# A change to a kernel

A Trainium2 kernel in raw Bass. Each change is traced through the code before it is run; then its result is given, and at the end why.

## The inputs

From the reference program:

~~~python
D_MODEL = 1024
BATCH = 1
SEQ = 512
DEPTH = 2
N_MEM = 256
D_MIX = D_MODEL
D_DIFF = D_MIX // 2
N_DIFF_HEADS = 4
DIFF_V_DIM = D_DIFF // N_DIFF_HEADS
DIFF_QK_DIM = DIFF_V_DIM // 2
ROPE_DIM = DIFF_QK_DIM // 4
ROPE_THETA = 500000.0
D_GMLP = D_MIX - D_DIFF
N_GMLP_GROUPS = 4
GMLP_GROUP_DIM = D_GMLP // N_GMLP_GROUPS
CHUNK = 128
Q_BLOCK = 128
N_CROSS_HEADS = 4
CROSS_HEAD_DIM = D_MODEL // N_CROSS_HEADS
D_FF = ((8 * D_MODEL // 3 + 255) // 256) * 256
D_IN = 3 * D_DIFF + 2 * D_GMLP
NORM_EPS = 1e-6
NEG_INF = -1e30
kernel_name = 'hybrid_diffattn_gmlp_macaron'
_drawn_inputs = setup_inputs
def setup_inputs(seed: int = 0) -> dict:
    key = jax.random.key(seed)
    ks = jax.random.split(key, 32)
    f32 = jnp.float32
    def nrm(k, shape, fan_in):
        return jax.random.normal(k, shape, f32) * (fan_in ** -0.5)
    def gain(k, shape):
        return 1.0 + 0.02 * jax.random.normal(k, shape, f32)
    L = DEPTH
    return {
        'x': jax.random.normal(ks[0], (BATCH, SEQ, D_MODEL), f32),
        'mem': jax.random.normal(ks[1], (BATCH, N_MEM, D_MODEL), f32),
        'positions': jnp.broadcast_to(jnp.arange(SEQ, dtype=jnp.int32)[None, :], (BATCH, SEQ)),
        'ffn1_norm': gain(ks[2], (L, D_MODEL)),
        'ffn1_wgu': nrm(ks[3], (L, D_MODEL, 2 * D_FF), D_MODEL),
        'ffn1_wd': nrm(ks[4], (L, D_FF, D_MODEL), D_FF),
        'mix_norm': gain(ks[5], (L, D_MODEL)),
        'w_in': nrm(ks[6], (L, D_MODEL, D_IN), D_MODEL),
        'lam_q1': 0.1 * jax.random.normal(ks[7], (L, DIFF_QK_DIM), f32),
        'lam_k1': 0.1 * jax.random.normal(ks[8], (L, DIFF_QK_DIM), f32),
        'lam_q2': 0.1 * jax.random.normal(ks[9], (L, DIFF_QK_DIM), f32),
        'lam_k2': 0.1 * jax.random.normal(ks[10], (L, DIFF_QK_DIM), f32),
        'subln': gain(ks[11], (L, DIFF_V_DIM)),
        'gmlp_ln_g': gain(ks[12], (L, N_GMLP_GROUPS, GMLP_GROUP_DIM)),
        'gmlp_ln_b': 0.02 * jax.random.normal(ks[13], (L, N_GMLP_GROUPS, GMLP_GROUP_DIM), f32),
        'gmlp_ws': nrm(ks[14], (L, N_GMLP_GROUPS, CHUNK, CHUNK), CHUNK),
        'gmlp_bs': gain(ks[15], (L, N_GMLP_GROUPS, CHUNK)),
        'w_out': nrm(ks[16], (L, D_MIX, D_MODEL), D_MIX),
        'cross_norm': gain(ks[17], (L, D_MODEL)),
        'mem_norm': gain(ks[18], (L, D_MODEL)),
        'cross_wq': nrm(ks[19], (L, D_MODEL, D_MODEL), D_MODEL),
        'cross_wkv': nrm(ks[20], (L, D_MODEL, 2 * D_MODEL), D_MODEL),
        'cross_wo': nrm(ks[21], (L, D_MODEL, D_MODEL), D_MODEL),
        'ffn2_norm': gain(ks[22], (L, D_MODEL)),
        'ffn2_wgu': nrm(ks[23], (L, D_MODEL, 2 * D_FF), D_MODEL),
        'ffn2_wd': nrm(ks[24], (L, D_FF, D_MODEL), D_FF),
        'final_norm': gain(ks[25], (D_MODEL,)),
    }
def setup_inputs(seed=0):
    import zlib
    import numpy as np
    out = dict(_drawn_inputs(seed))
    spreads = {}
    factors = {'ffn1_norm': 4.313,
     'lam_q2': 5.189,
     'subln': 4.606,
     'gmlp_ln_g': 8.0,
     'gmlp_ln_b': 8.0,
     'gmlp_bs': 5.954,
     'cross_norm': 8.0,
     'mem_norm': 8.0,
     'ffn2_norm': 6.488,
     'final_norm': 2.816}
    for name, (base, spread) in spreads.items():
        noise = np.random.default_rng([zlib.crc32(name.encode()), seed]).standard_normal(out[name].shape)
        drawn = base * np.exp(spread * noise) if base else spread * noise
        out[name] = __import__('jax').numpy.asarray(drawn.astype(out[name].dtype))
    for name, factor in factors.items():
        out[name] = (out[name] * factor).astype(out[name].dtype)
    return out
~~~

## The kernel

This version passes the check below. Parts that the changes do not touch are left out, as marked.

~~~python
import math
from contextlib import ExitStack
import numpy as np
import concourse.bass as bass
from concourse import mybir
P = 128
D = 1024
S = 512
M = 256
LAYERS = 2
FF = 2816
KT = D // P
# ... lines 13 to 22 left out
UP1 = 0
GV = UP1 + 20
# ... lines 25 to 32 left out
CO = WQ + 4
UP2 = CO + 4
UNITS = UP2 + 20
# ... lines 36 to 42 left out
CHUNKS = 8
# ... lines 44 to 46 left out
def chunk_tiles(c):
    return [2 * c, 2 * c + 1] if c < 2 else [3 * c - 2, 3 * c - 1, 3 * c]
def chunk_of(t):
    return t // 2 if t < 4 else 2 + (t - 4) // 3
def ffn_order():
    order = [("N", 0), ("N", 1), ("N", 2), ("N", 3), ("DA", 0), ("DB", 0), ("S", 0), ("DA", 1), ("S", 1),
             ("DB", 1), ("DA", 2), ("S", 2), ("S", 3), ("DB", 2), ("S", 4), ("S", 5)]
    for c in range(2, CHUNKS - 1):
        q = 3 * c
        order += [("S", q), ("DA", c + 1), ("S", q + 1), ("DB", c + 1), ("S", q + 2)]
    return [unit for unit in order if unit[0] != "S" or unit[1] < FAST]
FFN_ORDER = ffn_order()
FFN_AT = {name: n for n, name in enumerate(name for name in FFN_ORDER if name[0] != "S")}
assert len(FFN_AT) == FFN_UNITS == GV - UP1 == UNITS - UP2 and len(FFN_ORDER) == FFN_UNITS + FAST
# ... lines 61 to 71 left out
def gap_ends(n, gap):
    c, gaps = gap_products(n)
    return c, [m for m, t in gaps[gap] if t == len(chunk_tiles(c)) - 1]
def macaron_kernel(nc, x, mem, positions, ffn1_norm, ffn1_wgu, ffn1_wd, mix_norm, w_in,
# ... lines 76 to 86 left out
    with ctx:
        def sem(name):
            return ctx.enter_context(nc.semaphore(name))
        top = [16512]
        def sb(name, shape, dt=f32, at=None):
            size = 4 * int(np.prod(shape[1:]))
            size += -size % 32
            if at is None:
                at = top[0]
                top[0] += size
            return nc.alloc_sbuf_tensor_at(name, shape, dt, offset=at)
# ... lines 98 to 124 left out
        crs = sb("crs", [P, ST])
        lam_s = sb("lam_s", [P, 2, LAYERS])
# ... lines 127 to 132 stand in the diff
        hn_at = top[0]
        hn_hi = sb("hn_hi", [P, KT, S], f32r)
# ... lines 135 to 160 left out
        wn_hi = sb("wn_hi", [P, 1536], f32r, sh + 32 * K1)
        wn_lo = sb("wn_lo", [P, 1536], f32r, sh + 38 * K1)
        hid_hi = sb("hid_hi", [P, 5, S], f32r, sh + 44 * K1)
        hid_lo = sb("hid_lo", [P, 5, S], f32r, sh + 54 * K1)
# ... lines 165 to 234 left out
        w_split = sem("w_split")
# ... lines 236 to 281 left out
        n_scaled = sem("n_scaled")
        n_read = sem("n_read")
# ... lines 284 to 289 stand in the diff
        hid_ready = sem("hid_ready")
        small_loaded = sem("small_loaded")
# ... lines 292 to 354 left out
        def unit_no(L, u, i=0, per=2):
            return L * UNITS + u + per * i
        def used(L, u, i=0, per=2):
            return unit_no(L, u, i, per) + 3
# ... lines 359 to 372 left out
        def d_no(F, c, m):
            return (F * CHUNKS + c) * KT + m + 1
        def d_read_no(F, c, m):
            return (F * (CHUNKS - 1) + c) * KT + m + 1
        def wn_no(F, n):
            return F * 16 + n
        def wn_rounded_no(F, n):
            return F * 32 + n
        def down_bank(c, m):
            if c in (0, CHUNKS - 1):
                return 4 * (c > 0) + m % 4
# ... lines 384 to 388 left out
        def piece(w, spare, c, p):
            tiles = len(chunk_tiles(c))
            if (c, p) == (0, 3):
                return spare[:, 4, :].rearrange("p (t c) -> p t c", c=256)
            a = quarter_at(p, tiles)
            return w[:, a:a + tiles * 256].rearrange("p (t c) -> p t c", c=256)
        def raw_quarter(u, p, tiles):
            b = (p % 2) * 256
            return raw[:, u % 2, 0:tiles * 512].rearrange("p (t c) -> p t c", c=512)[:, :, b:b + 256]
        def unit_half(w, half):
            return w[:, 0, :].rearrange("p (g c) -> p g c", g=2)[:, :, half * 512:(half + 1) * 512]
        def unit_quarter(w, n):
            return w[:, 0, :].rearrange("p (g c) -> p g c", g=2)[:, :, n * 256:(n + 1) * 256]
        def n3_half(w, half):
            return w.rearrange("p (g c) -> p g c", g=2)[:, :, half * 512:(half + 1) * 512]
        block = ctx.enter_context(nc.Block())
        @block.sync
        def _(sp):
            def load(L, u, i, per, parts):
                assert len(parts) == 2
                sp.wait_ge(w_split, unit_no(L, u, i, per) + 1)
# ... lines 410 to 420 left out
            def load_down(L, u, tiles, half, wd):
                sp.wait_ge(w_split, unit_no(L, u) + 1)
                n = len(tiles)
                dst = raw[:, u % 2, 0:n * 512].rearrange("p (t c) -> p t c", c=512)
                for a, b in ((0, n - 1), (n - 1, n)):
                    src = wd[L, (tiles[0] + a) * P:(tiles[0] + b) * P, half * 512:(half + 1) * 512]
                    sp.dma_start(dst[:, a:b, :], src.rearrange("(t p) c -> p t c", p=P)).then_inc(w_loaded[u % 2], 16)
            def ffn_loads(L, up, wgu, wd):
                F = 2 * L + (up == UP2)
                for kind, i in FFN_ORDER:
                    if kind == "S":
                        if i < 2:
                            sp.wait_ge(w_used, used(L, up + 1))
# ... lines 434 to 440 left out
                    u = up + FFN_AT[kind, i]
# ... lines 442 to 447 left out
                    else:
                        load_down(L, u, chunk_tiles(i), "DA DB".split().index(kind), wd)
# ... lines 450 to 461 left out
            for L in range(0, LAYERS):
                ffn_loads(L, UP1, ffn1_wgu, ffn1_wd)
# ... lines 464 to 472 left out
                ffn_loads(L, UP2, ffn2_wgu, ffn2_wd)
# ... lines 474 to 481 left out
        def _(pool):
# ... lines 483 to 496 left out
            def add_square(sq_no, before, m2):
                pool.wait_ge(sq_ready, sq_no)
                pool.wait_ge(sum_ready, before)
                pool.tensor_tensor(out=sumsq[:, :], in0=sumsq[:, :], in1=tmp[:, m2, :], op=ALU.add)\
# ... lines 501 to 505 left out
            def stage_sums(L, stage, stats_before):
# ... lines 507 to 510 left out
                clear_sum(0)
# ... lines 512 to 519 stand in the diff
                pool.affine_select(out=wsr[:, :, :], in_=wsr[:, :, :], compare_op=ALU.is_ge, fill=0.0,
                                   base=0, pattern=[[0, HEADS], [-1, P]], channel_multiplier=1)\
# ... lines 522 to 535 left out
                        .then_inc(rh_ready, 1)
                stage_sums(L, 1, 2)
# ... lines 538 to 543 stand in the diff
        def _(act):
            def load_gains(dst, src):
# ... lines 546 to 557 left out
            def round_unit(L, u, i=0, per=2):
                n = unit_no(L, u, i, per)
# ... lines 560 to 563 left out
            def round_tile(no, m, gcol):
                act.wait_ge(h_ready, no)
                act.activation(hn_hi[:, slice(m, m + 1), :], h[:, slice(m, m + 1), :], ACT.Copy,
                               scale=gains[:, slice(gcol, gcol + 1)]).then_inc(hn_rounded, 1)
# ... lines 568 to 574 left out
            def round_masks():
                act.wait_ge(setup_pool, 6)
                act.wait_ge(setup_dve, 1)
                up, down = slice(0, 64), slice(64, P)
                act.activation(mask_r[up, 0, :], rb[up, 0:P], ACT.Copy)
                act.activation(mask_r[down, 0, :], rb[down, P:2 * P], ACT.Copy)
                act.activation(mask_r[up, 1, :], rb[up, 2 * P:3 * P], ACT.Copy)
                act.activation(mask_r[down, 1, :], rb[down, 0:P], ACT.Copy)
                act.activation(pick_r[up, 0, up], ident[up, up], ACT.Copy)
                act.activation(pick_r[down, 0, up], ident[down, down], ACT.Copy)
                act.activation(pick_r[up, 1, down], ident[up, up], ACT.Copy)
# ... lines 586 to 630 left out
            def ffn(L, f, up, stage, rb_no, gain, next_gain, next_unit):
                F = 2 * L + f
                base = unit_no(L, up)
                at_first = (L, f) == (0, 0)
                def wait_raw(kind, i):
                    u = up + FFN_AT[kind, i]
                    act.wait_ge(w_loaded[u % 2], 32 * (L * (UNITS // 2) + u // 2 + 1))
                    return u
                def pair_scaled(k):
                    if k >= 2:
                        act.wait_ge(t_made, F * 12 + 3 * (k - 1))
                    for b in range(2):
                        last = act.activation(tb[:, k % 2, b, :], h[:, k + 4 * b, :], ACT.Copy,
                                              scale=gains[:, gain + k + 4 * b:gain + k + 4 * b + 1])
# ... lines 645 to 654 left out
                def whole_hid(i):
                    act.wait_ge(n_read, whole_no(F, i))
                    act.activation(hid_hi[:, hid_slot(i), :], Gn[:, :], ACT.Copy).then_inc(hid_rounded, 1)
# ... lines 658 to 660 left out
                def fast_hid(q):
                    act.wait_ge(fast_prod, fast_no(F, q))
                    act.wait_ge(d_done, d_no(F, chunk_of(fast_tile(q) - 5) if q else 0, KT - 1))
                    act.activation(hid_hi[:, hid_slot(fast_tile(q)), :], G[:, q % 2, :], ACT.Copy).then_inc(hid_rounded, 1)
# ... lines 665 to 704 left out
                def third_round(half):
                    u = wait_raw("N", 3)
                    act.activation(n3_half(n3_hi, half), n3_half(raw[:, u % 2, :], half), ACT.Copy).then_inc(wn_rounded, 1)
                def down_round(c, p):
                    u = wait_raw("DA" if p < 2 else "DB", c)
                    if c == 1:
                        act.wait_ge(d_done, d_no(F, 0, 2 * p + 1) if p < 3 else d_no(F, 1, 1))
                    elif c and p < 2:
# ... lines 713 to 720 stand in the diff
                def first_pairs():
                    pair_scaled(0)
# ... lines 723 to 799 left out
                down_round(CHUNKS - 1, 0)
                u = wait_raw("DB", CHUNKS - 1)
# ... lines 802 to 804 left out
                down_round(CHUNKS - 1, 1)
                fast_hid(FAST - 1)
                def round_next(n):
                    u = next_unit + n
# ... lines 809 to 828 left out
            for L in range(0, LAYERS):
                ffn(L, 0, UP1, 0, L * 3 + 1, L * KT + G_FFN1, G_MIX, GV)
# ... lines 831 to 879 left out
                def gelu_gu(half):
                    act.wait_ge(gu_scaled, L * 2 + half + 1)
# ... lines 882 to 902 left out
                def round_mg(half):
                    act.wait_ge(mem_turned, L * 2 + half + 1)
                    for n in range(4):
                        m = 4 * half + n
                        act.activation(mg_hi[:, m, :], ps[:, 4 + n // 2, (n % 2) * M:(n % 2 + 1) * M], ACT.Copy,
                                       scale=gains[:, slice(L * KT + G_MEM + m, L * KT + G_MEM + m + 1)]).then_inc(mg_rounded, 1)
# ... lines 909 to 1026 left out
            for t in (0, 2):
                for c in range(2):
                    act.activation(o_sb[:, t, c * 512:(c + 1) * 512], ps[:, FIN_BANK[t] + c, :],
                                   ACT.Copy, scale=rtok[:, t:t + 1]).then_inc(fin_ready, 1)
        @block.vector
        def _(dve):
            def split_unit(L, u, i=0, per=2):
                s = u % 2
                dve.wait_ge(w_rounded, unit_no(L, u, i, per) + 1)
                z = 2048
                dve.tensor_tensor(out=w_lo[:, s, 0:z], in0=raw[:, s, 0:z], in1=w_hi[:, s, 0:z].bitcast(f32),
                                  op=ALU.subtract).then_inc(w_split, 1)
            def split_half(L, u, half):
                s = u % 2
                if half == 0:
                    dve.wait_ge(w_rounded, unit_no(L, u) + 1)
# ... lines 1043 to 1046 left out
                if half == 1:
                    last.then_inc(w_split, 1)
            def add_tile(products, m, bank, factor):
                dve.wait_ge(w_used, products)
                dve.scalar_tensor_tensor(out=h[:, slice(m, m + 1), :], in0=ps[:, bank:bank + 1, :], scalar=factor,
                                         in1=h[:, slice(m, m + 1), :], op0=ALU.mult, op1=ALU.add).then_inc(h_ready, 1)
            def low_tile(no, m, gcol):
                dve.wait_ge(hn_rounded, no)
                dve.scalar_tensor_tensor(out=hn_lo[:, slice(m, m + 1), :], in0=h[:, slice(m, m + 1), :],
                                         scalar=gains[:, slice(gcol, gcol + 1)],
                                         in1=hn_hi[:, slice(m, m + 1), :].bitcast(f32),
                                         op0=ALU.mult, op1=ALU.subtract).then_inc(hn_ready, 1)
# ... lines 1059 to 1068 left out
            dve.memset(msh[:, :], 0.0).then_inc(w_split, 2)
# ... lines 1070 to 1090 left out
            dve.tensor_tensor(out=unit_half(w_lo, 0), in0=unit_half(raw, 0), in1=unit_half(w_hi, 0).bitcast(f32),
                              op=ALU.subtract).then_inc(half_split, 1)
# ... lines 1093 to 1097 left out
            dve.tensor_tensor(out=unit_half(w_lo, 1), in0=unit_half(raw, 1), in1=unit_half(w_hi, 1).bitcast(f32),
                              op=ALU.subtract).then_inc(w_split, 1)
# ... lines 1100 to 1102 left out
            dve.tensor_scalar(msq[:, :], xsq[:, :], 1.0 / D, EPS, ALU.mult, ALU.add).then_inc(ms_ready, 1)
# ... lines 1104 to 1110 left out
            dve.tensor_reduce(lam_s[:, :, :], lam_pr[:, :, :, :], AX.X, ALU.add).then_inc(lam_sums_ready, 1)
            split_unit(0, 1)
            def angles():
# ... lines 1114 to 1128 left out
                dve.tensor_scalar(ang[:, 2, :, :], ang[:, 2, :, :], -1.0, math.pi / 2, ALU.mult, ALU.add)\
                   .then_inc(angles_ready, 1)
            angles()
            def head_gains():
# ... lines 1133 to 1136 left out
                setup(dve.tensor_tensor(out=neg_lam[:, :], in0=lam_s[:, 1, :], in1=lam_s[:, 0, :], op=ALU.subtract))
                for l in range(LAYERS):
                    setup(dve.tensor_scalar(neg_lam[:, l:l + 1], neg_lam[:, l:l + 1], -(0.8 - 0.6 * math.exp(-0.3 * l)),
                                            None, ALU.add))
            def ffn(L, f, up, stage, stat_no, next_gain, next_unit):
                F = 2 * L + f
                base = unit_no(L, up)
                final = (L, f) == (LAYERS - 1, 1)
                def pair_made(k):
# ... lines 1146 to 1149 left out
                    dve.tensor_tensor(out=t[0], in0=b[0], in1=b[1], op=ALU.subtract)
                    dve.tensor_tensor(out=t[2], in0=b[1], in1=b[3], op=ALU.subtract).then_inc(t_made, 1)
                    dve.wait_ge(t_made, no + 1)
                    dve.tensor_tensor(out=t[1], in0=t[2], in1=b[0], op=ALU.subtract).then_inc(t_made, 1)
                    dve.wait_ge(t_made, no + 2)
                    dve.tensor_tensor(out=t[3], in0=t[1], in1=b[2], op=ALU.add).then_inc(t_made, 1)
                def pair_low(k):
                    dve.wait_ge(t_rounded, F * 4 + k + 1)
                    dve.tensor_tensor(out=t_lo[:, k, :, :], in0=t_raw[:, k, :, :], in1=t_hi[:, k, :, :].bitcast(f32),
                                      op=ALU.subtract).then_inc(t_ready, 1)
                def slot_low(n, kind, i, slot, size):
                    u = up + FFN_AT[kind, i]
                    dve.wait_ge(w_rounded, base + n)
                    dve.tensor_tensor(out=w_lo[:, slot, 0:size], in0=raw[:, u % 2, 0:size],
                                      in1=w_hi[:, slot, 0:size].bitcast(f32), op=ALU.subtract).then_inc(w_split, 1)
# ... lines 1165 to 1181 left out
                def hid_low(t, src):
                    dve.wait_ge(hid_rounded, hid_no(F, t))
                    b = hid_slot(t)
                    dve.tensor_tensor(out=hid_lo[:, b, :], in0=src, in1=hid_hi[:, b, :].bitcast(f32), op=ALU.subtract)\
# ... lines 1186 to 1190 left out
                def gate0(q):
                    dve.wait_ge(y_copied, fast_no(F, q))
                    dve.tensor_tensor(out=G[:, q % 2, 0:HS], in0=ps[:, pair(q), 0:HS], in1=G[:, q % 2, 0:HS], op=ALU.add)\
# ... lines 1194 to 1198 left out
                def up1(q):
                    dve.wait_ge(first_product, step_no(F, q, 3))
                    dve.wait_ge(c_copied, fast_no(F, q))
                    dve.tensor_tensor(out=U[:, q % 2, HS:S], in0=ps[:, pair(q) + 1, 0:HS], in1=U[:, q % 2, HS:S],
                                      op=ALU.subtract).then_inc(u1_read, 1)
# ... lines 1204 to 1207 left out
                def up0(q):
                    dve.wait_ge(second_product, step_no(F, q, 3))
                    dve.wait_ge(b_copied, fast_no(F, q))
                    dve.tensor_tensor(out=U[:, q % 2, 0:HS], in0=ps[:, pair(q) + 1, 0:HS], in1=U[:, q % 2, 0:HS],
                                      op=ALU.subtract).then_inc(u0_read, 1)
# ... lines 1213 to 1221 left out
                def form_sums(q):
# ... lines 1223 to 1227 left out
                    dve.tensor_tensor(out=sums[:, 1:3, :], in0=sraw[q % 2][:, 512:1536].rearrange("p (a c) -> p a c", c=512),
                                      in1=a21.unsqueeze(1).to_broadcast([P, 2, 512]), op=ALU.add)\
                       .then_inc(form_summed, 1)
                    dve.wait_ge(form_summed, no + 1)
                    dve.tensor_tensor(out=sums[:, 3, :], in0=sums[:, 1, :], in1=a11, op=ALU.add).then_inc(form_summed, 1)
                    dve.wait_ge(form_summed, no + 2)
                    dve.tensor_tensor(out=sums[:, 0, :], in0=sums[:, 3, :], in1=a12, op=ALU.add).then_inc(form_summed, 1)
                def first_plain(q):
                    dve.wait_ge(first_rounded, 2 * (fast_no(F, q) - 1) + 1)
                    dve.tensor_tensor(out=form_lo[:, 0:1024], in0=sraw[q % 2][:, 1024:2048],
                                      in1=form_hi[:, 0:1024].bitcast(f32), op=ALU.subtract).then_inc(first_forms, 1)
                def first_sums(q):
                    dve.wait_ge(first_rounded, 2 * fast_no(F, q))
                    dve.tensor_tensor(out=form_lo[:, 1024:2048], in0=sums[:, 2:4, :].rearrange("p a c -> p (a c)"),
                                      in1=form_hi[:, 1024:2048].bitcast(f32), op=ALU.subtract).then_inc(first_forms, 1)
                def second_plain(q):
                    dve.wait_ge(second_rounded, 2 * (fast_no(F, q) - 1) + 1)
                    dve.tensor_tensor(out=more_lo[:, q % 2, 1024:1536], in0=sraw[q % 2][:, 512:1024],
                                      in1=more_hi[:, q % 2, 1024:1536].bitcast(f32), op=ALU.subtract).then_inc(s_split, 1)
                def second_sums(q):
                    dve.wait_ge(second_rounded, 2 * fast_no(F, q))
                    dve.tensor_tensor(out=more_lo[:, q % 2, 0:1024], in0=sums[:, 0:2, :].rearrange("p a c -> p (a c)"),
                                      in1=more_hi[:, q % 2, 0:1024].bitcast(f32), op=ALU.subtract).then_inc(second_forms, 1)
                def third_split(half):
                    u = up + FFN_AT["N", 3]
                    dve.wait_ge(wn_rounded, wn_rounded_no(F, 1 + half))
# ... lines 1254 to 1265 stand in the diff
                        dve.wait_ge(d_read, d_read_no(F, c - 1, m))
                    dve.scalar_tensor_tensor(out=h[:, m, :], in0=ps[:, down_bank(c, m), :], scalar=0.5, in1=h[:, m, :],
                                             op0=ALU.mult, op1=ALU.add).then_inc(d_read, 1)
# ... lines 1269 to 1272 left out
                def add_last(m):
                    dve.wait_ge(d_done, d_no(F, CHUNKS - 1, m))
                    dve.wait_ge(d_read, d_read_no(F, CHUNKS - 2, m))
                    dve.scalar_tensor_tensor(out=h[:, m, :], in0=ps[:, down_bank(CHUNKS - 1, m), :], scalar=0.5,
                                             in1=h[:, m, :], op0=ALU.mult, op1=ALU.add).then_inc(h_ready, 1)
# ... lines 1278 to 1287 left out
                if at_first:
# ... lines 1289 to 1292 left out
                    slot_low(3, "N", 2, 0, 2048)
                    whole_low(0)
# ... lines 1295 to 1313 stand in the diff
                    whole_low(2)
                    first_plain(0)
# ... lines 1316 to 1324 left out
                    add_part(0, 4)
                    second_sums(0)
# ... lines 1327 to 1335 stand in the diff
                    whole_gate(0)
                    third_split(0)
                    whole_scale(0)
                    whole_product(0)
# ... lines 1340 to 1357 stand in the diff
                    whole_low(2)
                    first_plain(0)
# ... lines 1360 to 1365 left out
                    add_part(0, 1)
                    second_sums(0)
# ... lines 1368 to 1376 stand in the diff
                for n in range(FAST):
                    c, r = gap_products(n)[0], (n - 4) % 3 if n >= 4 else None
                    if n == 0 and not at_first:
                        form_sums(1)
# ... lines 1381 to 1388 stand in the diff
                        add_gap(n - 1, 2)
# ... lines 1390 to 1399 left out
                    if n == 0:
                        second_plain(1)
# ... lines 1402 to 1414 stand in the diff
                        fast_scale(n - 1)
                    else:
                        up1(n - 1)
# ... lines 1418 to 1435 stand in the diff
                hid_low(fast_tile(FAST - 2), G[:, FAST % 2, :])
                add_gap(FAST - 1, 2)
# ... lines 1438 to 1444 stand in the diff
                                  op=ALU.subtract)
                gate1(FAST - 1)
                up0(FAST - 1)
# ... lines 1448 to 1454 stand in the diff
                    if final:
# ... lines 1456 to 1468 left out
                    add_last(m)
                after_add(0)
                after_add(1)
                add_last(4)
                split_unit(L, next_unit)
                for m in range(5, KT):
                    add_last(m)
                    after_add(m - 3)
                if f == 0:
                    split_unit(L, next_unit + 1)
                for m in range(KT - 3, KT):
                    after_add(m)
                if f == 1:
                    split_unit(L, next_unit + 1)
            for L in range(0, LAYERS):
# ... lines 1484 to 1488 left out
                ffn(L, 0, UP1, 0, L * 4 + 1, G_MIX, GV)
# ... lines 1490 to 1503 left out
                dve.tensor_scalar(vareps[:, :, :], mv[:, :, :, 1], EPS, None, ALU.add).then_inc(var_ready, 1)
                dve.wait_ge(mem_sq_ready, L * 2 + 2)
                dve.tensor_scalar(mss[:, 1, :], mss[:, 0, :], 1.0 / D, EPS, ALU.mult, ALU.add).then_inc(mem_ms_ready, 1)
                split_unit(L, KK)
                dve.wait_ge(rstd_ready, L + 1)
                for t in range(ST):
                    for g in range(HEADS):
                        last = dve.tensor_scalar(k_tok[:, t, g * P:(g + 1) * P], k_tok[:, t, g * P:(g + 1) * P],
                                                 mv[:, t, g, 0:1], rstd[:, t, g:g + 1], ALU.subtract, ALU.mult)
                    link(last)
                    link(dve.tensor_tensor(out=k_tok[:, t, :], in0=k_tok[:, t, :], in1=ln_g[:, :], op=ALU.mult))
                    dve.tensor_tensor(out=k_tok[:, t, :], in0=k_tok[:, t, :], in1=ln_b[:, :], op=ALU.add)\
                       .then_inc(vn_final, 1)
                for t in range(ST):
                    dve.wait_ge(vn_rounded, L * 4 + t + 1)
                    dve.tensor_tensor(out=gm_lo[:, :, t * P:(t + 1) * P],
                                      in0=k_tok[:, t, :].rearrange("p (g c) -> p g c", c=P),
                                      in1=gm_hi[:, :, t * P:(t + 1) * P].bitcast(f32), op=ALU.subtract)\
# ... lines 1522 to 1527 left out
                def rotate(n, tok):
# ... lines 1529 to 1536 left out
                    dve.tensor_tensor(out=part[:, :, 0:HALF], in0=a[:, :, 0:HALF], in1=b[:, :, HALF:], op=ALU.subtract)
                    dve.tensor_tensor(out=part[:, :, HALF:], in0=a[:, :, HALF:], in1=b[:, :, 0:HALF], op=ALU.add)\
# ... lines 1539 to 1548 left out
                dve.tensor_tensor(out=wsT_lo[:, :, :], in0=ps[:, 5, :].rearrange("p (g c) -> p g c", c=P),
                                  in1=wsT_hi[:, :, :].bitcast(f32), op=ALU.subtract).then_inc(wsT_ready, 1)
# ... lines 1551 to 1553 left out
                def scale_gu(half, bank):
                    dve.wait_ge(w_used, used(L, GU + half))
                    if half == 0:
                        dve.wait_ge(rb_ready, L * 3 + 2)
                    for b in range(2):
                        last = dve.tensor_tensor(out=gu[:, 2 * half + b, :], in0=ps[:, bank + b, :], in1=rb[:, :],
                                                 op=ALU.mult)
                    last.then_inc(gu_scaled, 1)
                def low_turned(n, hi, lo):
                    dve.wait_ge(qkT_rounded, L * 8 + n + 1)
                    t = n % ST
                    dve.tensor_tensor(out=lo[:, :, t * P:(t + 1) * P],
                                      in0=ps[:, t, :].rearrange("p (g c) -> p g c", c=P),
                                      in1=hi[:, :, t * P:(t + 1) * P].bitcast(f32), op=ALU.subtract)\
                       .then_inc(qkT_ready, 1)
                def gate_chunk(t):
# ... lines 1570 to 1574 left out
                    link(dve.tensor_tensor(out=tmp[:, t % 2, :], in0=ps[:, 6 + t % 2, :], in1=bs_b[:, :], op=ALU.add))
# ... lines 1576 to 1578 left out
                def low_gm(t):
                    dve.wait_ge(gm_rounded, L * 4 + t + 1)
                    dve.tensor_tensor(out=gm_lo[:, :, t * P:(t + 1) * P],
                                      in0=tmp[:, t % 2, :].rearrange("p (g c) -> p g c", c=P),
                                      in1=gm_hi[:, :, t * P:(t + 1) * P].bitcast(f32), op=ALU.subtract)\
                       .then_inc(gm_ready, 1)
                def low_mg(half):
                    for n in range(4):
                        m = 4 * half + n
                        if n % 2 == 0:
                            dve.wait_ge(mg_rounded, L * 8 + m + 2)
                        dve.scalar_tensor_tensor(out=mg_lo[:, m, :], in0=ps[:, 4 + n // 2, (n % 2) * M:(n % 2 + 1) * M],
                                                 scalar=gains[:, slice(L * KT + G_MEM + m, L * KT + G_MEM + m + 1)],
                                                 in1=mg_hi[:, m, :].bitcast(f32), op0=ALU.mult, op1=ALU.subtract)\
# ... lines 1593 to 1623 left out
                def turned_low(s):
# ... lines 1625 to 1627 left out
                    dve.tensor_tensor(out=wT_lo[:, 0:qb + 1, qb * P:(qb + 1) * P],
                                      in0=ps[:, 0, 0:(qb + 1) * P].rearrange("p (k c) -> p k c", c=P),
                                      in1=wT_hi[:, 0:qb + 1, qb * P:(qb + 1) * P].bitcast(f32),
                                      op=ALU.subtract).then_inc(wT_ready, 1)
# ... lines 1632 to 1642 left out
                def kv_low(s):
# ... lines 1644 to 1647 left out
                    dve.tensor_tensor(out=lo, in0=ps[:, kv_bank(n), :].rearrange("p (k c) -> p k c", c=M),
                                      in1=hi.bitcast(f32), op=ALU.subtract).then_inc(kv_ready, 1)
# ... lines 1650 to 1702 left out
                def low_qc(hd):
                    b = hd % 2
                    dve.wait_ge(qc_rounded, L * 4 + hd + 1)
                    dve.tensor_tensor(out=qc_lo[:, b, :, :], in0=ps[:, 4 + 2 * b:6 + 2 * b, :],
                                      in1=qc_hi[:, b, :, :].bitcast(f32), op=ALU.subtract).then_inc(qc_ready, 1)
# ... lines 1708 to 1727 left out
                for hd in range(HEADS):
                    dve.wait_ge(wc_rounded, L * 4 + hd + 1)
                    dve.tensor_tensor(out=wc_lo[:, :, :], in0=ps[:, 2:4, :], in1=wc_hi[:, :, :].bitcast(f32),
                                      op=ALU.subtract).then_inc(wc_ready, 1)
# ... lines 1732 to 1739 left out
                    dve.tensor_tensor(out=o_lo[:, 2 * hd:2 * hd + 2, :], in0=ps[:, 2:4, :],
                                      in1=o_hi[:, 2 * hd:2 * hd + 2, :].bitcast(f32), op=ALU.subtract)\
# ... lines 1742 to 1745 left out
                ffn(L, 1, UP2, 3, L * 4 + 4, G_FFN1 + KT, UNITS)
# ... lines 1747 to 1755 left out
        def _(pe):
# ... lines 1757 to 1760 left out
            def wait_unit(L, u, i=0, per=2):
                pe.wait_ge(w_split, unit_no(L, u, i, per) + 3)
# ... lines 1763 to 1801 left out
            def ffn(L, f, up, stage):
                F = 2 * L + f
                base = unit_no(L, up)
                start_of_all = (L, f) == (0, 0)
                final = (L, f) == (LAYERS - 1, 1)
                def wait_split(kind, i):
                    pe.wait_ge(w_split, base + FFN_AT[kind, i] + 3)
# ... lines 1809 to 1840 left out
                    last.then_inc(w_used, 1)
                def send_rb():
                    pe.wait_ge(r_ready, L * 4 + (1 if f == 0 else 4))
                    broadcast(rtok, 6 if start_of_all else 7, rb_done)
                def third_unit():
                    pe.wait_ge(wn_ready, wn_no(F, 1))
                    pe.wait_ge(rb_ready, L * 3 + (1 if f == 0 else 3))
                    pe.wait_ge(n_read, whole_no(F, 0))
                    for k in range(KT):
                        if k == 4:
                            wait_split("N", 3)
# ... lines 1852 to 1856 left out
                def down_tile(bank, t, weights, first, stop):
                    b = hid_slot(t)
                    return product(ps[:, bank, :], weights[0], weights[1], hid_hi[:, b, :], hid_lo[:, b, :], first, stop)
                def first_chunk():
                    pe.wait_ge(hid_ready, hid_no(F, 1))
                    for m in range(KT):
                        p = m // 2
                        if m >= 4:
                            pe.wait_ge(d_read, d_read_no(F, 0, m - 4))
                        if m % 2 == 0:
                            if p % 2 == 0:
                                pe.wait_ge(wn_ready, wn_no(F, 2 + p // 2))
                            else:
                                wait_split("DA" if p == 1 else "DB", 0)
                        for t in range(2):
                            a = (quarter_at(p, 2) if p < 3 else 0) + t * 256 + (m % 2) * P
                            weights = (wn_hi[:, a:a + P], wn_lo[:, a:a + P]) if p < 3 else \
                                      (hid_hi[:, 4, a:a + P], hid_lo[:, 4, a:a + P])
                            last = down_tile(m % 4, t, weights, t == 0, t == 1)
                        last.then_inc(d_done, 1)
                def gap(n, g):
                    c, gaps = gap_products(n)
                    tiles = chunk_tiles(c)
                    for m, t in gaps[g]:
                        p = m // 2
                        if t == 0:
# ... lines 1883 to 1887 left out
                                pe.wait_ge(d_read, d_read_no(F, c, m - 2))
                            else:
                                pe.wait_ge(d_read, d_read_no(F, c - 1, m + 6))
                            if m % 2 == 0:
                                if p % 2 == 0:
                                    pe.wait_ge(wn_ready, wn_no(F, 2 + 2 * c + p // 2))
                                else:
                                    wait_split("DA" if p == 1 else "DB", c)
                        if m == 0:
                            pe.wait_ge(hid_ready, hid_no(F, tiles[t]))
                        a = quarter_at(p, len(tiles)) + t * 256 + (m % 2) * P
                        last = down_tile(down_bank(c, m), tiles[t], (wn_hi[:, a:a + P], wn_lo[:, a:a + P]),
# ... lines 1900 to 1902 left out
                def last_chunk():
                    c = CHUNKS - 1
                    tiles = chunk_tiles(c)
                    def one(m, n):
                        if m < 4:
                            a = (m // 2) * 768 + n * 256 + (m % 2) * P
                            weights = wn_hi[:, a:a + P], wn_lo[:, a:a + P]
                        else:
                            a = n * 512 + (m % 4) * P
                            weights = more_hi[:, 0, a:a + P], more_lo[:, 0, a:a + P]
                        return down_tile(down_bank(c, m), tiles[n], weights, n == 0, n == 2)
                    pe.wait_ge(wn_ready, wn_no(F, 2 + 2 * c))
                    pe.wait_ge(u0_read, fast_no(F, FAST - 3))
                    for n in range(2):
                        pe.wait_ge(hid_ready, hid_no(F, tiles[n]))
                        for m in range(2):
                            one(m, n)
                    wait_split("DA", c)
# ... lines 1921 to 1927 left out
                    for m in range(4, KT):
                        pe.wait_ge(h_ready, tile_no(L, stage, m - 4))
                        if m == 4:
                            wait_split("DB", CHUNKS - 1)
# ... lines 1932 to 2347 left out
~~~

## The check

Each version is built for the chip and then run in the instruction-level simulator with its race detector on. The run must end, and the outputs must be finite and agree with the reference within bounds. A version can fail by a data race, a semaphore race, a deadlock, NaN or inf, wrong values, a read of memory that it has not written, or a refusal by the build. The simulator fills memory that was never written with NaN and refuses most reads of bytes that still belong to an earlier tile.

## Change 1, to the kernel above

~~~diff
--- before.py
+++ after.py
@@ -127,6 +127,7 @@
         pos_t = sb("pos_t", [P, ST])
         invf = sb("invf", [P, HALF])
         ang = sb("ang", [P, 3, ST, HALF])
+        mark = sb("mark", [P, 8])
         assert top[0] <= BULK, top[0]
         top[0] = BULK
         h = sb("h", [P, KT, S])
@@ -284,6 +285,7 @@
         n_done = sem("n_done")
         wn_rounded = sem("wn_rounded")
         wn_ready = sem("wn_ready")
+        low_added = sem("low_added")
         d_done = sem("d_done")
         d_read = sem("d_read")
         hid_rounded = sem("hid_rounded")
@@ -512,8 +514,20 @@
                 for m in range(KT):
                     if (L, stage, m) != (LAYERS - 1, 3, KT - 1):
                         add_square(tile_no(L, stage, m) - KT, sum_no(L, stage, m) - 1, m % 2)
+            def add_low(F, c, p):
+                u = (UP1 if F % 2 == 0 else UP2) + FFN_AT["DA" if p < 2 else "DB", c]
+                pool.wait_ge(wn_rounded, wn_rounded_no(F, 3 + 4 * c + p))
+                pool.dma_start(piece(wn_lo, hid_lo, c, p), raw_quarter(u, p, len(chunk_tiles(c))), accum_op=ALU.add)\
+                    .then_inc(low_added, 16)
+                pool.wait_ge(low_added, 16 * (F * 30 + 4 * c + p + 1))
+                pool.memset(mark[:, :], 0.0).then_inc((wn_ready, w_split)[p % 2], 2 if (c, p) == (CHUNKS - 1, 1) else 1)
+            def down_lows(F):
+                for c in range(CHUNKS):
+                    for p in range(4 if c < CHUNKS - 1 else 2):
+                        add_low(F, c, p)
             for L in range(0, LAYERS):
                 inverse_rms(L * 4 + 1)
+                down_lows(2 * L)
                 stage_sums(L, 0, 1)
                 inverse_rms(L * 4 + 2)
                 pool.wait_ge(small_loaded, L * 64 + 64)
@@ -538,6 +552,7 @@
                 inverse_rms(L * 4 + 3)
                 stage_sums(L, 2, 3)
                 inverse_rms(L * 4 + 4)
+                down_lows(2 * L + 1)
                 stage_sums(L, 3, 4)
             inverse_rms(LAYERS * 4 + 1)
         @block.scalar
@@ -713,8 +728,9 @@
                         act.wait_ge(d_done, d_no(F, c - 1, KT - 1 if c == 2 else 5 + 2 * p))
                     elif c:
                         act.wait_ge(d_done, d_no(F, c, 2 * p - 3))
-                    act.activation(piece(wn_hi, hid_hi, c, p), raw_quarter(u, p, len(chunk_tiles(c))), ACT.Copy)\
-                       .then_inc(wn_rounded, 1)
+                    act.activation(piece(wn_hi, hid_hi, c, p), raw_quarter(u, p, len(chunk_tiles(c))), ACT.Copy)
+                    act.activation(piece(wn_lo, hid_lo, c, p), raw_quarter(u, p, len(chunk_tiles(c))), ACT.Copy,
+                                   scale=-1.0).then_inc(wn_rounded, 1)
                 def round_third():
                     act.wait_ge(w_used, base + 3)
                     slot_round("N", 2, 0, 2048)
@@ -1254,12 +1270,6 @@
                     dve.tensor_tensor(out=n3_half(n3_lo, half), in0=n3_half(raw[:, u % 2, :], half),
                                       in1=n3_half(n3_hi, half).bitcast(f32), op=ALU.subtract)\
                        .then_inc((wn_ready, w_split)[half], 1)
-                def down_split(c, p):
-                    u = up + FFN_AT["DA" if p < 2 else "DB", c]
-                    dve.wait_ge(wn_rounded, wn_rounded_no(F, 3 + 4 * c + p))
-                    dve.tensor_tensor(out=piece(wn_lo, hid_lo, c, p), in0=raw_quarter(u, p, len(chunk_tiles(c))),
-                                      in1=piece(wn_hi, hid_hi, c, p).bitcast(f32), op=ALU.subtract)\
-                       .then_inc((wn_ready, w_split)[p % 2], 2 if (c, p) == (CHUNKS - 1, 1) else 1)
                 def add_part(c, m):
                     dve.wait_ge(d_done, d_no(F, c, m))
                     if c:
@@ -1295,19 +1305,15 @@
                     third_split(0)
                     third_split(1)
                     whole_gate(1)
-                    down_split(0, 0)
                     whole_scale(1)
                     whole_product(1)
-                    down_split(0, 1)
                     whole_low(1)
                     first_pairs()
                     pair_made(2)
                     pair_made(3)
                     pair_low(2)
                     pair_low(3)
-                    down_split(0, 2)
                     whole_gate(2)
-                    down_split(0, 3)
                     whole_scale(2)
                     whole_product(2)
                     form_sums(0)
@@ -1327,9 +1333,7 @@
                     add_part(0, 5)
                     whole_low(3)
                     add_part(0, 6)
-                    down_split(1, 0)
                     add_part(0, 7)
-                    down_split(1, 1)
                 else:
                     slot_low(3, "N", 2, 0, 2048)
                     dve.wait_ge(rb_ready, L * 3 + (1 if f == 0 else 3))
@@ -1340,18 +1344,14 @@
                     third_split(1)
                     whole_low(0)
                     whole_gate(1)
-                    down_split(0, 0)
                     whole_scale(1)
                     whole_product(1)
-                    down_split(0, 1)
                     whole_low(1)
                     pair_made(2)
                     pair_made(3)
                     pair_low(2)
                     pair_low(3)
-                    down_split(0, 2)
                     whole_gate(2)
-                    down_split(0, 3)
                     whole_scale(2)
                     whole_product(2)
                     form_sums(0)
@@ -1368,9 +1368,7 @@
                     add_part(0, 2)
                     whole_low(3)
                     add_part(0, 3)
-                    down_split(1, 0)
                     add_part(0, 4)
-                    down_split(1, 1)
                     add_part(0, 5)
                     add_part(0, 6)
                     add_part(0, 7)
@@ -1381,8 +1379,6 @@
                     if n >= 2:
                         fast_product_(n - 2)
                         second_plain(n)
-                    if n == 4:
-                        down_split(c, 0)
                     if n >= 2:
                         hid_low(fast_tile(n - 2), G[:, n % 2, :])
                     if n:
@@ -1402,13 +1398,10 @@
                         second_sums(1)
                         first_sums(1)
                         add_gap(0, 1)
-                        down_split(1, 2)
                     elif n < 4:
                         form_sums(n + 1)
                         up1(n - 1)
                         add_gap(n, 0)
-                        if n == 1:
-                            down_split(1, 3)
                         gate1(n - 1)
                         first_sums(n + 1)
                         up0(n - 1)
@@ -1418,18 +1411,10 @@
                         add_gap(n, 0)
                         if n + 1 < FAST:
                             form_sums(n + 1)
-                        if r == 0:
-                            down_split(c, 1)
-                        if r == 2:
-                            down_split(c + 1, 0)
                         if n + 1 < FAST:
                             first_sums(n + 1)
                         add_gap(n, 1)
-                        if r == 0:
-                            down_split(c, 2)
                         gate1(n - 1)
-                        if r == 1:
-                            down_split(c, 3)
                         up0(n - 1)
                         fast_scale(n - 1)
                 fast_product_(FAST - 2)
@@ -1438,7 +1423,6 @@
                 up1(FAST - 1)
                 add_gap(FAST, 0)
                 add_gap(FAST, 1)
-                down_split(CHUNKS - 1, 0)
                 dve.wait_ge(w_rounded, base + FFN_UNITS)
                 u = up + FFN_UNITS - 1
                 dve.tensor_tensor(out=more_lo[:, 0, :], in0=raw[:, u % 2, 0:1536], in1=more_hi[:, 0, :].bitcast(f32),
@@ -1448,7 +1432,6 @@
                 fast_scale(FAST - 1)
                 fast_product_(FAST - 1)
                 add_gap(FAST, 2)
-                down_split(CHUNKS - 1, 1)
                 hid_low(fast_tile(FAST - 1), G[:, (FAST - 1) % 2, :])
                 def after_add(m):
                     no = tile_no(L, stage, m)
~~~

### Trace

1. The diff, in its order.
- `mark` is added: `[P, 8]` fp32, 32 bytes per partition, before `assert top[0] <= BULK`.
- `low_added` is a new semaphore.
- Pool gains `add_low` and `down_lows`: an accumulating DMA from `raw` into a piece of `wn_lo` or `hid_lo[:, 4, :]`, a wait, then a memset of `mark` that raises `wn_ready` or `w_split`. It runs once per FFN, before `stage_sums` 0 and 3.
- `down_round` on ScalarE writes the hi piece and then the negated rounded value into the lo piece. `wn_rounded` moves to the second write.
- `down_split` and all its calls leave VectorE. Those calls carried the `wn_rounded` waits and the `wn_ready` and `w_split` increments.

2. Arithmetic of the low piece. ScalarE writes the f32r rounding of `-raw`, the negative of the hi piece if rounding is symmetric. The DMA then adds `raw`, which leaves `raw - hi`, the old value. The Trainium skill's DMA page allows accumulate and cast only on the GpSimd path, and treats a float32r destination as a cast. The DMA is on `pool`, so it is on the right path. Both sides are SBUF and have the same `p t c` shape: 2 or 3 tiles by 256 columns. Values look right.

3. Does the DMA start before ScalarE has finished its lo write? `pool.wait_ge(wn_rounded, wn_rounded_no(F, 3 + 4 * c + p))` follows the increment on the second activation. For (0,0) it is F*32+3, after third rounds 1 and 2. For (1,0) it is F*32+7. For (7,1) it is F*32+32. This closes.

4. Count of `low_added`. Pieces per FFN are 7*4 + 2 = 30. F=0 (0,0) waits for 16, (1,0) for 80, (7,1) for 480. F=1 (0,0) waits for 496 = 16*31. Each DMA is waited for before the next starts, so no two share the count. The memset and its increment come only after all 16. This closes.

5. WAR on the lo pieces. ScalarE waits for `d_done` before overwriting a wn_hi piece, and the same PE products read hi and lo. The new lo write is behind that wait too. What else may lie over `wn_lo` at c=0 is in left-out lines.

6. Totals of `wn_ready` and `w_split`. `w_split` takes one per unit with odd p, and 2 at (7,1) for DA7 and DB7. `wn_ready` takes 1 from `third_split(0)` and 15 from even p, and `wn_no` steps by 16. Totals agree with the old ones. Who raises them has changed: formerly VectorE alone within an FFN, now VectorE for the N units and Pool for the D units. `second_plain` raises `s_split`, so the S units stay out of it.

7. Does anything order VectorE's increment for N3 before Pool's for DA0? PE waits `wait_split("N", 3)`, value base+3+3 = base+6. The intended increment is `third_split(1)` on VectorE. Pool's (0,1) is meant to give base+7. Pool waits only for `wn_rounded` F*32+4 and its own DMA.
- ScalarE's `down_round(0, p)` needs `w_loaded` of DA0. For c=0 neither `if c == 1` nor the two `elif` branches adds a wait.
- DA0 is FFN unit 4 and uses raw slot 0. SP loads it once `w_split` reaches base+5, which is N2's split, not N3's.
- In the non-first FFN, VectorE runs `third_split(0)`, `whole_scale(0)`, `whole_product(0)`, then `third_split(1)`. Nothing printed makes Pool wait for that.
So VectorE may still be short of `third_split(1)` when Pool raises `w_split` to base+6. PE's wait is then met by the wrong increment, and n3_lo's second half may be unwritten. The same count lets SP pass its base+6 wait for DB0 (unit 5, slot 1) and overwrite raw slot 1 while `third_split(1)` still has to read N3.

8. Does ScalarE's own order close step 7? Its schedule between `third_round` and `down_round(0, 1)` is left out. It would have to wait there for a VectorE result issued after `third_split(1)`, such as `n_read` of tile 1. The old VectorE order put `down_split(0, 1)` ahead of `whole_low(1)`, consistent with ScalarE rounding that piece before `whole_hid(1)`; that does not settle it. No printed wait closes the question.

9. `wn_ready` has the same shape. `third_unit` waits `wn_no(F, 1)`, meant for `third_split(0)` on VectorE. Pool's (0,0) raises it on F*32+3 alone. In-order issue on VectorE used to separate the two; now two queues raise one semaphore. `wn_no(F, 2)` in `first_chunk` can likewise be reached only by both, so only the lower wait is ambiguous.

10. The other end. The `more_lo` subtract of DB7 on VectorE reads `raw[:, 1, 0:1536]` and has no increment. The old `down_split(7, 1)` behind it raised `w_split` by 2 and so covered it. Now Pool raises those 2 after ScalarE's `down_round(7, 1)`, which waits `d_done` of chunk 6, tile 7. PE's tile 7 waits `d_read` (6,5). Chunk 6 has 24 products over nine gaps, so tile 5 is presumably added before the last gap, ahead of the subtract. SP's load of next_unit+1 waits base+22, which Pool's +2 meets, and it overwrites slot 1 with nothing printed ordering VectorE's read. This may be a data race, later in the run.

11. PE's read of `more_lo` in `last_chunk`: for m=4 it waits `h_ready` of tile 0, raised by `add_last(0)`, which VectorE issues after the subtract. The same in-order covering that the old increment gave holds here. This closes.

12. Do the end increments mix as well? `split_unit(L, next_unit)` comes after `add_last(4)`, which needs PE past `wait_split("DB", 7)`, hence Pool's 2. That order holds.

13. Deadlock? Pool has no printed duty within an FFN that `down_lows` delays; `stage_sums` needs the finished tiles, which come later. No cycle shows. `mark` is written only by Pool and never read. Its 32 bytes cannot be weighed against `BULK` from the printed lines.

14. Weighing. Two engines now raise `w_split` and `wn_ready` with no printed order between N3 and the first down pieces, and PE and SP wait on those counts. This is met first, at the head of an FFN. The suspected raw overwrite of step 10 would follow at its end. The forecast is a semaphore race, with a data race as the near alternative.

Verdict before the run: it fails with a semaphore race (chance of passing: 7 in 100).

### Result

The version failed with a semaphore race.

~~~text
SemaphoreRace: Pool (I-848) increments semaphore 175:wn_ready from 1 to 2 and is not ordered after PE (I-10279)'s wait for it >= 1, which can be met by DVE (I-5086) (incremented it to 1) and also by this update: on hardware the wait may pass after either.
~~~

## Trying a fix

Step 9 found it: Pool's (0, 0) raises wn_ready 1 to 2 without following DVE's third_split(0), which PE's wait >= 1 counts. Pool must first wait for N3's w_split count, closing step 7 too. Step 10 needs Pool's last increment behind VectorE's more_lo read; u0_read supplies that.

~~~diff
--- before.py
+++ after.py
@@ -521,6 +521,9 @@
                     .then_inc(low_added, 16)
                 pool.wait_ge(low_added, 16 * (F * 30 + 4 * c + p + 1))
+                if (c, p) == (CHUNKS - 1, 1):
+                    pool.wait_ge(u0_read, fast_no(F, FAST - 1))
                 pool.memset(mark[:, :], 0.0).then_inc((wn_ready, w_split)[p % 2], 2 if (c, p) == (CHUNKS - 1, 1) else 1)
             def down_lows(F):
+                pool.wait_ge(w_split, unit_no(F // 2, UP1 if F % 2 == 0 else UP2) + FFN_AT["N", 3] + 3)
                 for c in range(CHUNKS):
                     for p in range(4 if c < CHUNKS - 1 else 2):
~~~

Pool's first increment now follows both third_split calls, so each lower count belongs to VectorE alone. The final two w_split counts follow up0(FAST - 1), which VectorE issues after reading raw for more_lo. Both waits stand no later than the old down_split calls, so no new cycle is expected. The remaining risks are the unprinted fast_no definition, likely shared by all engines, and aliases or waits that the removed VectorE calls covered. Chance of passing: 75 in 100.

The patched version failed with a data race.

~~~text
RaceCondition: Single-core race (core 0)
WRITE(mark_81) without proper synchronization with prior op WRITE(mark_81) which is Pool instruction #16, but this WRITE is only synchronized with Pool instructions through #14.
Prior Instruction I-849 :  PL Memset wait:S[low_added]>=16 out=[dt.float32@mark_81_set:[[8, 128], [1, 8]]] mode=Const constant=0  update:S[wn_ready]++1
Current Instruction I-853 :  PL Memset wait:S[low_added]>=32 out=[dt.float32@mark_81_set:[[8, 128], [1, 8]]] mode=Const constant=0  update:S[w_split]++1
~~~

### A second try, on top of the first

The first fault is gone: the run passed wn_ready and reached a second fault it hid. I-849 is the (0, 0) memset of mark, after low_added >= 16, raising wn_ready. I-853 is the (0, 1) memset, after low_added >= 32, raising w_split. Both write all of mark. Pool's waits between them count its DMAs and ScalarE's rounding, never the first memset, so this write is synchronized only through instruction 14 while the prior write is 16. The change set it off by reusing mark at every pair (c, p). Each memset must be known complete before the next. Its own increment says so: wn_no(F, 2 + 2 * c + p // 2) for even p, unit_no + 3 for odd p. Waiting there needs no storage and covers all later pairs and the next FFN.

~~~diff
--- before.py
+++ after.py
@@ -524,4 +524,8 @@
                     pool.wait_ge(u0_read, fast_no(F, FAST - 1))
                 pool.memset(mark[:, :], 0.0).then_inc((wn_ready, w_split)[p % 2], 2 if (c, p) == (CHUNKS - 1, 1) else 1)
+                if p % 2 == 0:
+                    pool.wait_ge(wn_ready, wn_no(F, 2 + 2 * c + p // 2))
+                else:
+                    pool.wait_ge(w_split, unit_no(F // 2, u) + 3)
             def down_lows(F):
                 pool.wait_ge(w_split, unit_no(F // 2, UP1 if F % 2 == 0 else UP2) + FFN_AT["N", 3] + 3)
~~~

Each wait is met only once the memset just issued has raised its count: (0, 0) gives F * 16 + 2, (0, 1) gives base + 7, and (7, 1) passes base + 21 by its step of 2. Pool waits only on its own increments, so no cycle arises, and VectorE's later increments follow the counted ones. The remaining risk is a hazard on the lo pieces or raw that the removed VectorE calls used to order in unprinted lines. Chance of passing: 73 in 100.

The patched version passed the check.

The patched version passes; it was not run on a chip. The pass bears out that `fast_no` is within Pool's reach, which the first try called likely. The two waits of the first try were not run apart from each other, and no message named the `w_split` twin or the `raw` overwrite. The patch cures the fault and keeps the DMA path. It gives up overlap: even the DMA of piece (0, 0) waits for `third_split(1)`, and the last increment waits past the `more_lo` read for `up0(FAST - 1)`.

## Why change 1 failed

An increment that could meet a wait is safe when it is ordered after that wait, or after the increments which the wait counted. The first message shows the rule broken. Before the change one in-order queue, VectorE's, held both `third_split` and `down_split`, so the second could not come first. The patch orders Pool after the counted increments.

The second fault has a rule of its own in the check: two writes by Pool instructions to the same bytes need a wait or an explicit drain that shows the first complete, even though Pool issues both. The waits before the later memset counted other instructions. Both memsets write 0.0 and nothing reads `mark`, so this fault puts no output value at risk. The waits that the second try adds therefore only satisfy the check; the first try's wait at the head of `down_lows` removes the fault that the first message reports.

A chip could be harmed by the first fault (not run). If Pool's increment came first, PE could read `n3_lo` before it is written. In the first FFN `whole_low(0)` stands before `third_split(0)`, so the `n_read` wait likely does not cover it; part of ScalarE's order is left out.

The trace in hindsight. The forecast of a semaphore race was right. Step 9 holds the reported pair; step 7 put the `w_split` twin first, which the message does not name. Step 13 weighs only the space of `mark`; the repeated writes to it failed the second run.

The end of step 9 does not follow: Pool's (0, 2) also raises `wn_ready`, and no printed wait orders it after VectorE's `third_split(0)`, so the printed lines do not show that `wn_no(F, 2)` can be reached only by both.

Steps 7 and 8 rested on ScalarE's left-out order, step 10 partly on the left-out gap table. The first result settles only the `wn_ready` doubt. In the patched version Pool's wait at the head of `down_lows` closes the doubt about the `w_split` twin, and the wait for `u0_read` closes the one about step 10's overwrite.

To carry over. When part of a semaphore's increments moves from one in-order engine to another, take every wait on that semaphore and check that each later increment is ordered, either after the increments which the wait is meant to count or after the wait itself; matching totals do not show this. For the check, see also that a dummy write which carries an increment is ordered after the one before it, where both write the same bytes.
